# A change to a kernel

A Trainium2 kernel in Tile for eight cores. Each change is traced through the code before it is run; then its result is given, and at the end why.

## The inputs

From the reference program:

~~~python
D_MODEL = 2048
BATCH = 1
SEQ = 256
DEPTH = 2
N_A = DEPTH // 2
N_B = DEPTH - N_A
POOL_WINDOWS = (2, 4, 8, 16)
N_POOL_GROUPS = len(POOL_WINDOWS)
POOL_GROUP = D_MODEL // N_POOL_GROUPS
N_DIFF_HEADS = D_MODEL // 256
DIFF_HEAD_DIM = D_MODEL // N_DIFF_HEADS // 2
V_HEAD_DIM = 2 * DIFF_HEAD_DIM
ROT_DIM = DIFF_HEAD_DIM // 4
ROPE_THETA = 500000.0
Q_BLOCK = 128
D_FF = -(-8 * D_MODEL // (3 * 256)) * 256
EPS = 1e-6
kernel_name = "yoco_pool_diffattn_hybrid"
_drawn_inputs = setup_float32
def setup_float32(seed: int = 0) -> dict:
    key = jax.random.key(0)
    ks = jax.random.split(key, 20)
    f32 = jnp.float32
    D = D_MODEL
    def gain(k, shape):
        return 1.0 + 0.05 * jax.random.normal(k, shape, f32)
    return {
        "x": jax.random.normal(ks[0], (BATCH, SEQ, D), f32),
        "norm_mix_pre": gain(ks[1], (DEPTH, D)),
        "norm_mix_post": gain(ks[2], (DEPTH, D)),
        "norm_ffn_pre": gain(ks[3], (DEPTH, D)),
        "norm_ffn_post": gain(ks[4], (DEPTH, D)),
        "w_pool": jax.random.normal(ks[5], (N_A, N_POOL_GROUPS, POOL_GROUP, POOL_GROUP), f32) * POOL_GROUP ** -0.5,
        "pool_scale": 1.0 + 0.1 * jax.random.normal(ks[6], (N_A, D), f32),
        "kv_norm": gain(ks[7], (D,)),
        "w_kv": jax.random.normal(ks[8], (D, 2 * D), f32) * D ** -0.5,
        "w_q": jax.random.normal(ks[9], (N_B, D, D), f32) * D ** -0.5,
        "lambda_q1": 0.1 * jax.random.normal(ks[10], (N_B, DIFF_HEAD_DIM), f32),
        "lambda_k1": 0.1 * jax.random.normal(ks[11], (N_B, DIFF_HEAD_DIM), f32),
        "lambda_q2": 0.1 * jax.random.normal(ks[12], (N_B, DIFF_HEAD_DIM), f32),
        "lambda_k2": 0.1 * jax.random.normal(ks[13], (N_B, DIFF_HEAD_DIM), f32),
        "subln_gain": gain(ks[14], (N_B, V_HEAD_DIM)),
        "w_o": jax.random.normal(ks[15], (N_B, D, D), f32) * D ** -0.5,
        "w_ffn_gate": jax.random.normal(ks[16], (DEPTH, D, D_FF), f32) * D ** -0.5,
        "w_ffn_up": jax.random.normal(ks[17], (DEPTH, D, D_FF), f32) * D ** -0.5,
        "w_ffn_down": jax.random.normal(ks[18], (DEPTH, D_FF, D), f32) * D_FF ** -0.5,
    }
def setup_float32(seed=0):
    import zlib
    import numpy as np
    out = dict(_drawn_inputs(seed))
    spreads = {}
    factors = {}
    for name, (base, spread) in spreads.items():
        noise = np.random.default_rng([zlib.crc32(name.encode()), seed]).standard_normal(out[name].shape)
        drawn = base * np.exp(spread * noise) if base else spread * noise
        out[name] = __import__('jax').numpy.asarray(drawn.astype(out[name].dtype))
    for name, factor in factors.items():
        out[name] = (out[name] * factor).astype(out[name].dtype)
    return out
def setup_inputs():
    return {k: jnp.asarray(v).astype(jnp.bfloat16) for k, v in setup_float32(0).items()}
~~~

## The kernel

This version passes the check below. Parts that the changes do not touch are left out, as marked.

~~~python
import math
from contextlib import ExitStack
import ml_dtypes
import numpy as np
import concourse.bass as bass
from concourse import mybir
from concourse.replica_groups import CoreAddress, get_dma_mask_from_physical, logical_to_physical_core_id
BF = mybir.dt.bfloat16
F32 = mybir.dt.float32
I32 = mybir.dt.int32
AF = mybir.ActivationFunctionType
ALU = mybir.AluOpType
AX = mybir.AxisListType
D = 2048
S = 256
NC = 8
KC = 16
FF = 704
EPS = 1e-6
WINDOWS = (2, 4, 8, 16)
LAMBDA_INIT = 0.8 - 0.6 * math.exp(-0.3)
GROUPS = [list(range(8))]
def input_shard_spec():
    eight = ("core_a", "core_b", "hbm")
    return {
        "w_ffn_gate": (None, None, eight),
        "w_ffn_up": (None, None, eight),
        "w_ffn_down": (None, eight, None),
        "w_q": (None, None, eight),
        "w_o": (None, eight, None),
    }
# ... lines 32 to 65 left out
def _f32_consts():
    inv = 500000.0 ** (-np.arange(0, 32, 2, dtype=np.float64) / 32)
    ang = np.arange(S, dtype=np.float64)[None, :] * inv[:, None]
    cos = np.ones((128, S))
    sin = np.zeros((128, S))
    cos[0:16] = np.cos(ang)
    cos[16:32] = np.cos(ang)
    sin[0:16] = np.sin(ang)
    sin[16:32] = np.sin(ang)
    return np.concatenate([cos, sin], axis=1).astype(np.float32)
_ROUTES = {}
# ... lines 77 to 93 left out
class Order:
    def __init__(self):
        self.now = 0.0
        self.events = {}
        self.tasks = []
        self.free = {"g": [0, 1, 2, 3, 4, 5], "y": [0], "st": [0]}
    def add(self, prio, gen):
        self.tasks.append({"prio": prio, "at": 0.0, "event": None, "bank": None, "gen": gen, "give": None})
    def drive(self, gen):
        give = None
        while True:
            try:
                step = gen.send(give)
            except StopIteration:
                return
            give = self.free[step[1]].pop(0) if step[0] == "acq" else None
            if step[0] == "rel":
                self.free[step[1]].append(step[2])
            elif step[0] == "set":
                self.events[step[1]] = step[2]
            elif step[0] == "wait":
                return
    def ready(self, t):
        if t["event"] is not None:
            if t["event"] not in self.events:
                return False
            t["at"], t["event"] = max(t["at"], self.events[t["event"]]), None
        return t["bank"] is None or bool(self.free[t["bank"]])
    def run(self):
        while self.tasks:
            ready = [t for t in self.tasks if self.ready(t)]
            assert ready, [(t["event"], t["bank"]) for t in self.tasks]
            due = [t for t in ready if t["at"] <= self.now]
            if not due:
                self.now = min(t["at"] for t in ready)
                continue
            t = min(due, key=lambda t: t["prio"])
            if t["bank"] is not None:
                t["give"], t["bank"] = self.free[t["bank"]].pop(0), None
            give, t["give"] = t["give"], None
            try:
                step = t["gen"].send(give)
            except StopIteration:
                self.tasks.remove(t)
                continue
            if step[0] == "pe":
                self.now += step[1]
                t["at"] = self.now
            elif step[0] == "lat":
                t["at"] = self.now + step[1]
            elif step[0] == "set":
                self.events[step[1]] = self.now + step[2]
            elif step[0] == "acq":
                t["bank"] = step[1]
            elif step[0] == "rel":
                self.free[step[1]].append(step[2])
            else:
                t["event"] = step[1]
def kernel(tc, ins, outs):
# ... lines 153 to 157 left out
    with ExitStack() as st:
        const = st.enter_context(tc.sbuf_pool(name="const", bufs=1))
# ... lines 160 to 162 left out
        hb = [const.tile([128, 8, 256], BF, name=f"hb{h}") for h in range(2)]
        rin = [const.tile([128, 2048], BF, name=f"rin{h}") for h in range(2)]
# ... lines 165 to 174 left out
MM = 66
AG_PIECES = ((0, 4), (4, 8), (8, 16))
NSEM = 6 * len(AG_PIECES) + 6 * 4 + 2 + 14
SCALE = 128.0 ** -0.5
def v3(ap):
    return ap.rearrange("p (k t) -> p k t", t=16)
class Kernel:
    def __init__(self, tc, ins, outs, pid, const, wpool, work, psum, hb, rin, cc, sems, bfc_d, f32c_d, ptab_d):
        self.__dict__.update(locals())
        self.nc = tc.nc
        self.last_pe = None
        self.inc = 16
    def mm(self, out, lhsT, rhs, start, stop, **kw):
        self.last_pe = self.nc.tensor.matmul(out, lhsT=lhsT, rhs=rhs, start=start, stop=stop, **kw)
    def bank(self, cls):
        i = yield ("acq", cls)
        tag = f"{cls}{i}"
        return self.psum.tile([128, 512], F32, name=tag, tag=tag, bufs=1), ("rel", cls, i)
    def wt(self, shape, dt, name, tag=None, bufs=1):
        return self.work.tile(shape, dt, name=name, tag=tag or name, bufs=bufs)
    def rsqrt(self, out, ms, tmp, scale=1.0):
        p = ms.shape[0]
        self.nc.scalar.activation(tmp, ms, AF.Ln, bias=self.eps[0:p, :], scale=scale)
        self.nc.scalar.activation(out, tmp, AF.Exp, scale=-0.5)
    def load(self, out, in_, after=None):
        d = self.nc.sync.dma_start(out=out, in_=in_)
        if after is not None:
            self.tc.add_manual_dep(
                d.ins, after.ins.name,
                mybir.DependencyInfo(mybir.DependencyClass.Sync, mybir.DependencyReason.DATA), reason="paced load",
            )
        return d
# ... lines 207 to 219 left out
    def settle(self, keep):
        for entry in [e for e in self.sent[: len(self.sent) - keep] if e[1] == e[3]]:
            self.sent.remove(entry)
            local, n, srcs, _ = entry
            self.cc.wait_inc(local, n, acquire_for_writing=srcs, block_collective=True)
    def send_ag(self, h, hs, k0, k1, key):
        if k0 == 0:
            self.settle(1)
            self.sent.append([next(self.sems), 0, [hs[:]], 16 * len(AG_PIECES)])
            self.ag_entry = self.sent[-1]
        self.ag_entry[1] += 16
        sem = next(self.sems)
        a, b = 16 * k0, 16 * k1
        self.exchange(sem, self.ag_entry[0], lambda d: hs[:, a:b], lambda r: self.hb[h][:, r, a:b])
        self.pending[key] = (sem, self.hb[h][:, :, a:b])
    def send_a2a(self, h, src, c, key):
        if key[:-1] not in self.a2a:
            self.settle(1)
# ... lines 238 to 248 left out
    def arrive(self, key):
        sem, ap = self.pending.pop(key)
        self.cc.wait_inc(sem, 16, acquire=[ap])
    def setup(self):
        nc, const, wpool, ins, pid = self.nc, self.const, self.wpool, self.ins, self.pid
        self.pending, self.sent, self.a2a = {}, [], {}
        self.xo = const.tile([64, D], BF, name="xo")
        self.ptab = const.tile([64, 256], BF, name="ptab_s")
        nc.scalar.preload_act_table_set("natural_log_exp_and_others")
        sA = nc.s_assert_within(
            nc.sync.snap((pid > 0) * (pid * 16 - 16)), 0, 96,
            skip_runtime_bounds_check_because="pid is in 0..7, so the start is 0 or 16 * (pid - 1)",
        )
        self.load(self.xo[0:32, :], ins["x"][0, bass.ds(sA, 32), :])
        self.load(self.xo[32:64, :], ins["x"][0, bass.ds(pid * 16 + 112, 32), :])
        self.load(self.ptab[:], self.ptab_d[bass.ds(pid * 64, 64), :])
        g1t = const.tile([128, 128], BF, name="g1t")
        bfc = const.tile([128, 1552], BF, name="bfc_s")
        nc.scalar.dma_start(out=bfc[:, 0:144], in_=self.bfc_d[:, 0:144])
        for i, n in enumerate(["norm_mix_pre", "norm_mix_post", "norm_ffn_pre", "norm_ffn_post"]):
            nc.scalar.dma_start(out=g1t[32 * i : 32 * i + 32, :], in_=ins[n][:, :].rearrange("l (k p) -> (l k) p", p=128))
        g2t = const.tile([32, 128], BF, name="g2t")
        nc.gpsimd.dma_start(out=g2t[16:32, :], in_=ins["pool_scale"][0, :].rearrange("(k p) -> k p", p=128))
        nc.gpsimd.dma_start(out=g2t[0:16, :], in_=ins["kv_norm"][:].rearrange("(k p) -> k p", p=128))
        f32c = const.tile([128, 512], F32, name="f32c_s")
        gtok = const.tile([128, 256], BF, name="gtok")
# ... lines 275 to 279 left out
        for g in range(4):
            t = self.sm()
            self.load(t[:].rearrange("p (k n) -> p k n", k=4), ins["w_pool"][0, g, :, :].rearrange("(k p) n -> p k n", p=128))
            self.wp.append(t[:].rearrange("p (k n) -> p k n", k=4))
        self.gu = {0: [None] * 8, 1: [None] * 8}
        self.wd = {}
        self.wdz = const.tile([128, 2, 2048], BF, name="wdz")
        self.load_gu(0, 0)
        self.load_gu(0, 1)
        self.eps = const.tile([128, 1], F32, name="eps")
        self.ones = const.tile([128, 128], F32, name="ones")
        self.blk = const.tile([128, 128], F32, name="blk")
        self.acts = [const.tile([128, 6, 128], BF, name=f"act{h}") for h in range(2)]
        nc.vector.memset(self.eps[:], EPS)
        nc.vector.memset(self.ones[:], 1.0 / D)
        for a in self.acts:
            nc.gpsimd.memset(a[0:64, 0, :], 0.0)
        nc.gpsimd.memset(self.wdz[0:64, :, :], 0.0)
        ps = self.psum.tile([128, 512], F32, name="g5", tag="g5", bufs=1)
        self.mm(ps[:, 0:128], g1t[:], self.ident, True, True)
        self.mm(ps[:, 128:160], g2t[:], bfc[0:32, 0:32], True, True)
        self.G = const.tile([128, 160], F32, name="G")
        nc.vector.tensor_copy(self.G[:], ps[:, 0:160])
        self.xT = [const.tile([128, 256], F32, name=f"xT{h}") for h in range(2)]
        self.sxx = [const.tile([128, 16], F32, name=f"sxx{h}") for h in range(2)]
        self.xgp = [const.tile([128, 256], F32, name=f"xgp{h}") for h in range(2)]
    def setup_late(self):
        nc, const, ins = self.nc, self.const, self.ins
        nc.gpsimd.dma_start(out=self.bfc[:, 144:1552], in_=self.bfc_d[:, 144:1552])
        nc.gpsimd.dma_start(out=self.f32c[:], in_=self.f32c_d[:, :])
        for j in range(8):
            src = ins["norm_ffn_post"][1, 256 * j : 256 * j + 256].partition_broadcast(16)
            nc.gpsimd.dma_start(out=self.gtok[16 * j : 16 * j + 16, :], in_=src)
    def lambdas(self):
        nc, const, ins = self.nc, self.const, self.ins
        g3t = const.tile([6, 128], BF, name="g3t")
        nc.gpsimd.dma_start(out=g3t[0:2, :], in_=ins["subln_gain"][0, :].rearrange("(k p) -> k p", p=128))
        for i, n in enumerate(["lambda_q1", "lambda_k1", "lambda_q2", "lambda_k2"]):
            nc.gpsimd.dma_start(out=g3t[2 + i : 3 + i, :], in_=ins[n][:, :])
        yield ("lat", 0)
        ps, rel = yield from self.bank("g")
        self.mm(ps[:, 0:6], g3t[:], self.bfc[0:6, 0:6], True, True)
        G = const.tile([128, 6], F32, name="G3")
        nc.vector.tensor_copy(G[:], ps[:, 0:6])
        lp = const.tile([128, 2], F32, name="lp")
        lv = G[:, 2:6].rearrange("p (a b) -> p a b", b=2)
        nc.vector.tensor_tensor(lp[:].unsqueeze(2), lv[:, :, 0:1], lv[:, :, 1:2], ALU.mult)
        self.mm(ps[:, 8:10], self.ones[:], lp[:], True, True)
        le = const.tile([128, 2], F32, name="le")
        nc.scalar.activation(le[:], ps[:, 8:10], AF.Exp, scale=float(D))
        yield rel
        self.nlam = const.tile([128, 1], F32, name="nlam")
        nc.vector.tensor_tensor(self.nlam[:], le[:, 1:2], le[:, 0:1], ALU.subtract)
        nc.vector.tensor_scalar(self.nlam[:], self.nlam[:], -LAMBDA_INIT, None, ALU.add)
        self.subg = const.tile([128, 2], F32, name="subg")
        nc.vector.tensor_scalar(self.subg[:], G[:, 0:2], 1.0 - LAMBDA_INIT, None, ALU.mult)
        nc.vector.tensor_copy(self.blk[:], self.bfc[:, 400:528])
    def gain(self, vec, l=0):
        i = {"mix_pre": 0, "mix_post": 32, "ffn_pre": 64, "ffn_post": 96, "kv": 128, "pool": 144}[vec] + 16 * l
        return self.G[:, i : i + 16]
    def sm(self):
        return self.wpool.tile([128, 2048], BF, name="sm", tag="sm", bufs=8)
    def load_gu(self, l, kp, after=None):
        t = self.wpool.tile([128, 2, 1408], BF, name="gu", tag="gu", bufs=8)
        for i, n in enumerate(("w_ffn_gate", "w_ffn_up")):
            src = self.ins[n][l, 256 * kp : 256 * kp + 256, :].rearrange("(k p) n -> p k n", p=128)
            self.load(t[:, :, FF * i : FF * i + FF], src, after)
        self.gu[l][kp] = t
    def load_wd(self, l, c, after=None):
        t = self.wpool.tile([128, 5, 512], BF, name="wd", tag="wd", bufs=4)
        w = self.ins["w_ffn_down"][l, 64:704, 512 * c : 512 * c + 512]
        self.load(t[:], w.rearrange("(k p) n -> p k n", p=128), after)
        if c == 0:
            self.load(self.wdz[64:128, l, :], self.ins["w_ffn_down"][l, 0:64, :], after)
        self.wd[l, c] = t
    def loads(self):
        ins, pid = self.ins, self.pid
        q = ins["w_q"][0, :, :].rearrange("(k p) n -> p k n", p=128)
        k = ins["w_kv"][:, bass.ds(pid * 256, 256)].rearrange("(k p) n -> p k n", p=128)
        v = ins["w_kv"][:, bass.ds(pid * 256 + 2048, 256)].rearrange("(k p) n -> p k n", p=128)
        self.wqkv = {}
        for half in range(2):
            for n, src, g in (("q", q, self.gain("mix_pre", 1)), ("k", k, self.gain("kv")), ("v", v, self.gain("kv"))):
                t = self.sm()
                t3 = t[:].rearrange("p (k n) -> p k n", k=8)
                self.load(t3, src[:, 8 * half : 8 * half + 8, :], self.last_pe)
                self.wqkv[n, half] = (t3, g[:, 8 * half : 8 * half + 8])
                yield ("lat", 1800)
                yield ("set", "w%s%d" % (n, half), 2500)
        self.wo = []
        for i in range(2):
            t = self.sm()
            self.load(t[:], ins["w_o"][0, 128 * i : 128 * i + 128, :], self.last_pe)
            self.wo.append(t)
            yield ("lat", 2200)
        yield ("set", "wo", 2500)
        for kp in range(8):
            self.load_gu(1, kp, self.last_pe)
            yield ("set", "gu1_%d" % kp, 5000)
            yield ("lat", 3000)
        for c in range(4):
            self.load_wd(1, c, self.last_pe)
            yield ("set", "wd1_%d" % c, 5000)
            yield ("lat", 3000)
    def scale_weights(self):
        for half in range(2):
            for n in "qkv":
                yield ("wait", "w%s%d" % (n, half))
                t3, g = self.wqkv[n, half]
                for k in range(8):
                    self.nc.vector.tensor_scalar(t3[:, k, :], t3[:, k, :], g[:, k : k + 1], None, ALU.mult)
                    if k % 2:
                        yield ("lat", 300)
                yield ("set", "s%s%d" % (n, half), 100)
    def pool(self):
        nc, const, xo = self.nc, self.const, self.xo
        ssq = const.tile([64, 3], F32, name="ssq")
# ... lines 397 to 404 left out
        r0 = const.tile([64, 2], F32, name="r0")
# ... lines 406 to 408 left out
        mixT = const.tile([128, 16, 32], BF, name="mixT")
        sums = []
        for b in range(2):
            ps, rel = yield from self.bank("g")
            for kk in range(8):
                k = 8 * b + kk
                self.mm(ps[:, 64 * kk : 64 * kk + 64], xo[:, 128 * k : 128 * k + 128], pv[:, k // 4, :], True, True)
            pr = ps[:].rearrange("p (k c) -> p k c", k=8)
            nc.vector.tensor_tensor(
                mixT[:, 8 * b : 8 * b + 8, :], pr[:, :, 0:32],
                self.gain("mix_pre", 0)[:, 8 * b : 8 * b + 8].unsqueeze(2).to_broadcast([128, 8, 32]), ALU.mult,
            )
            for h in range(2):
                nc.scalar.copy(v3(self.xT[h][:])[:, 8 * b : 8 * b + 8, :], pr[:, :, 32 + 16 * h : 48 + 16 * h])
            yield rel
        for h in range(2):
            x3 = v3(self.xT[h][:])
            nc.vector.tensor_tensor(v3(self.xgp[h][:]), x3, self.gain("ffn_pre", 0).unsqueeze(2).to_broadcast([128, 16, 16]), ALU.mult)
            sq = self.wt([128, 16, 16], F32, "psq", bufs=2)
            nc.scalar.activation(sq[:], x3, AF.Square)
            rd = self.wt([128, 16], F32, "prd", bufs=2)
            nc.vector.tensor_reduce(rd[:], sq[:].rearrange("p k t -> p t k"), AX.X, ALU.add)
            sums.append(rd)
        self.yp = const.tile([128, 16, 32], F32, name="yp")
        ps, rel = yield from self.bank("g")
        for g in range(4):
            for f in range(4 * g, 4 * g + 4):
                for c4 in range(4):
                    self.mm(
                        ps[:, 32 * f : 32 * f + 32], self.wp[g][:, c4, 128 * (f % 4) : 128 * (f % 4) + 128],
                        mixT[:, 4 * g + c4, :], c4 == 0, c4 == 3,
                    )
            nc.vector.tensor_tensor(
                self.yp[:, 4 * g : 4 * g + 4, :], ps[:, 128 * g : 128 * g + 128].rearrange("p (k t) -> p k t", t=32),
                self.gain("pool")[:, 4 * g : 4 * g + 4].unsqueeze(2).to_broadcast([128, 4, 32]), ALU.mult,
            )
            if g == 0:
                p, prel = yield from self.bank("y")
                for h in range(2):
                    self.mm(p[:, 16 * h : 16 * h + 16], self.ones[:], sums[h][:], True, True)
                    nc.scalar.copy(self.sxx[h][:], p[:, 16 * h : 16 * h + 16])
                yield prel
            yield ("set", "yp%d" % g, 0)
            yield ("wait", "stop")
        yield rel
    def prep(self, h, g_pre):
        nc = self.nc
        x3 = v3(self.xT[h][:])
        sq = self.wt([128, 16, 16], F32, "psq", bufs=2)
        nc.scalar.activation(sq[:], x3, AF.Square)
        rd = self.wt([128, 16], F32, "prd", bufs=2)
        nc.vector.tensor_reduce(rd[:], sq[:].rearrange("p k t -> p t k"), AX.X, ALU.add)
        p, rel = yield from self.bank("y")
        self.mm(p[:, 0:16], self.ones[:], rd[:], True, True)
        nc.scalar.copy(self.sxx[h][:], p[:, 0:16])
        yield rel
        if g_pre is not None:
            nc.vector.tensor_tensor(v3(self.xgp[h][:]), x3, g_pre.unsqueeze(2).to_broadcast([128, 16, 16]), ALU.mult)
    def chain(self, h, key, g_post, g_pre, out_key, next_pre, pool=False):
        nc = self.nc
        x3 = v3(self.xT[h][:])
        S4 = self.wt([128, 3, 16, 16], F32, "S4%d" % h)
        yg = self.wt([128, 256], F32, "yg%d" % h)
        ygp = self.wt([128, 256], F32, "ygp%d" % h) if g_pre is not None else yg
        yg3, ygp3 = v3(yg[:]), v3(ygp[:])
        rd = self.wt([128, 4, 48], F32, "rd%d" % h)
        y = sb = None
        def stat(c, sb):
            self.mm(sb[:, 0:48], self.ones[:], rd[:, c, :], c == 0, c == 3)
        for c in range(4):
            ks = slice(4 * c, 4 * c + 4)
            if pool:
                yield ("wait", "yp%d" % c)
                yc = self.yp[:, ks, 16 * h : 16 * h + 16]
            else:
                yield ("wait", key + str(c))
                if y is None:
                    y, yrel = yield from self.bank("y")
                self.arrive(key + str(c))
                for k in range(4 * c, 4 * c + 4):
                    self.mm(y[:, 16 * k : 16 * k + 16], self.rin[h][:, 128 * k : 128 * k + 128], self.sel16, True, True)
                yc = v3(y[:, 0:256])[:, ks, :]
            if c:
                if sb is None:
                    sb, srel = yield from self.bank("g" if pool else "st")
                stat(c - 1, sb)
            yield ("pe", 140)
            def bc(g):
                return g[:, ks].unsqueeze(2).to_broadcast([128, 4, 16])
            nc.vector.tensor_tensor(yg3[:, ks, :], yc, bc(g_post), ALU.mult)
            nc.scalar.activation(S4[:, 0, ks, :], yc, AF.Square)
            nc.vector.tensor_tensor(S4[:, 2, ks, :], x3[:, ks, :], yg3[:, ks, :], ALU.mult)
            nc.scalar.activation(S4[:, 1, ks, :], yg3[:, ks, :], AF.Square)
            nc.vector.tensor_reduce(
                rd[:, c, :].rearrange("p (s t) -> p s t", s=3), S4[:, :, ks, :].rearrange("p s k t -> p s t k"), AX.X, ALU.add
            )
            if g_pre is not None:
                nc.vector.tensor_tensor(ygp3[:, ks, :], yg3[:, ks, :], bc(g_pre), ALU.mult)
        if y is not None:
            yield yrel
        yield ("lat", 1100)
        stat(3, sb)
        yield ("pe", 130)
        r1 = self.wt([128, 16], F32, "r1%d" % h)
        r2 = self.wt([128, 16], F32, "r2%d" % h)
        tmp = self.wt([128, 16], F32, "rtmp%d" % h)
        a = self.wt([128, 16], F32, "ra%d" % h)
        self.rsqrt(r1[:], sb[:, 0:16], tmp[:])
        nc.vector.tensor_tensor(a[:], sb[:, 16:32], r1[:], ALU.mult)
        nc.vector.scalar_tensor_tensor(a[:], sb[:, 32:48], 2.0, a[:], ALU.mult, ALU.add)
        nc.vector.tensor_tensor(a[:], a[:], r1[:], ALU.mult)
        nc.vector.tensor_tensor(a[:], a[:], self.sxx[h][:], ALU.add)
        self.rsqrt(r2[:], a[:], tmp[:])
        yield srel
        def bt(r, n=16):
            return r[:].unsqueeze(1).to_broadcast([128, n, 16])
        t = self.wt([128, 256], F32, "xn%d" % h)
        src = self.xgp[h] if g_pre is not None else self.xT[h]
        nc.vector.tensor_tensor(v3(t[:]), ygp3, bt(r1), ALU.mult)
        nc.vector.tensor_tensor(t[:], t[:], src[:], ALU.add)
        hs = self.wt([128, 256], BF, "hs", bufs=4)
        for i, (k0, k1) in enumerate(AG_PIECES):
            d = nc.vector.tensor_tensor(v3(hs[:])[:, k0:k1, :], v3(t[:])[:, k0:k1, :], bt(r2, k1 - k0), ALU.mult)
            self.last_hs = d
            self.send_ag(h, hs, k0, k1, out_key + str(i))
            yield ("set", out_key + str(i), (4600, 5800, 8200)[i])
        if pool:
            yield ("wait", "stop")
        yield ("lat", 1800)
        if g_pre is not None:
            nc.vector.tensor_tensor(yg3, yg3, bt(r1), ALU.mult)
            nc.vector.tensor_tensor(self.xT[h][:], self.xT[h][:], yg[:], ALU.add)
        else:
            nc.vector.tensor_copy(self.xT[h][:], t[:])
        yield ("set", "x_" + out_key, 400)
        if next_pre != "final":
            yield ("lat", 600)
            yield from self.prep(h, next_pre)
    BANKS = (
        (FF - 64, 0, 128, 256),
        (384, 512, FF + 64, FF + 192),
        (FF + 320, FF + 448, FF + 576),
    )
    def hview(self, h, k):
        return self.hb[h][:, :, 16 * k : 16 * k + 16]
    def gu_evac(self, h, bi, p, s):
        nc, a = self.nc, self.acts[h]
        p3 = p[:].rearrange("p (b t) -> p b t", t=128)
        lo, hi = slice(0, 64), slice(64, 128)
        if bi == 2:
            nc.vector.tensor_tensor(a[:, 3:6, :], s[:, 3:6, :], p3[:, 0:3, :], ALU.mult)
            return
        n = 4 if bi == 0 else 2
        e = self.wt([128, 4, 128], F32, "sig")
        e = e[:, 0:n, :]
        nc.scalar.activation(e, p3[:, 0:n, :], AF.Exp, scale=-1.0)
        nc.scalar.activation(e, e, AF.Ln, bias=1.0)
        nc.scalar.activation(e, e, AF.Exp, scale=-1.0)
        if bi == 0:
            nc.vector.tensor_tensor(s[lo, 1:4, :], p3[hi, 1:4, :], e[hi, 1:4, :], ALU.mult)
            nc.vector.tensor_tensor(s[hi, 0:3, :], p3[lo, 1:4, :], e[lo, 1:4, :], ALU.mult)
            nc.vector.tensor_tensor(s[hi, 5, :], p3[lo, 0, :], e[lo, 0, :], ALU.mult)
            nc.vector.tensor_tensor(a[hi, 0, :], s[hi, 0, :], p3[hi, 0, :], ALU.mult)
        else:
            nc.vector.tensor_tensor(s[lo, 4:6, :], p3[hi, 0:2, :], e[hi, 0:2, :], ALU.mult)
            nc.vector.tensor_tensor(s[hi, 3:5, :], p3[lo, 0:2, :], e[lo, 0:2, :], ALU.mult)
            nc.vector.tensor_tensor(a[:, 1:3, :], s[:, 1:3, :], p3[:, 2:4, :], ALU.mult)
    def gu_mm(self, l, h, p, bi, k, start, stop):
        t = self.gu[l][k // 2]
        for j, o in enumerate(self.BANKS[bi]):
            self.mm(
                p[:, 128 * j : 128 * j + 128], t[:, k % 2, o : o + 128], self.hview(h, k), start and j == 0, stop,
                skip_group_check=True,
            )
    def ffn(self, l, h, in_key, out_key, phases, bank_split=False):
        s = self.wt([128, 6, 128], F32, "silu%d" % h)
        banks, rels = [None] * 3, [None] * 3
        arrived = 0
        groups = [(0,), (1, 2)] if bank_split else [(0, 1, 2)]
        for grp in groups:
            for k0, k1 in phases:
                if grp[0] == 0:
                    for i, (a, b) in enumerate(AG_PIECES):
                        if i == arrived and a < k1:
                            yield ("wait", in_key + str(i))
                            self.arrive(in_key + str(i))
                            arrived += 1
                for kp in range(k0 // 2, k1 // 2):
                    yield ("wait", "gu%d_%d" % (l, kp))
                for bi in grp:
                    if banks[bi] is None:
                        banks[bi], rels[bi] = yield from self.bank("g")
                    n = len(self.BANKS[bi])
                    for j, o in enumerate(self.BANKS[bi]):
                        for k in range(k0, k1):
                            t = self.gu[l][k // 2]
                            self.mm(
                                banks[bi][:, 128 * j : 128 * j + 128], t[:, k % 2, o : o + 128], self.hview(h, k),
                                k == 0 and j == 0, k == 15, skip_group_check=True,
                            )
                        yield ("pe", (k1 - k0) * MM)
                    if k1 == 16:
                        self.gu_evac(h, bi, banks[bi], s)
                        yield rels[bi]
        yield ("lat", 900)
        for c in range(4):
            yield ("wait", "wd%d_%d" % (l, c))
            p, rel = yield from self.bank("g")
            for kc in range(6):
                w = self.wd[l, c][:, kc - 1, :] if kc else self.wdz[:, l, 512 * c : 512 * c + 512]
                self.mm(p[:], self.acts[h][:, kc, :], w, kc == 0, kc == 5)
                if kc % 2:
                    yield ("pe", 8 * MM)
            d = self.wt([128, 512], BF, "dnp", bufs=12)
            if c % 2:
                nc_op = self.nc.vector.tensor_copy(d[:], p[:])
            else:
                nc_op = self.nc.scalar.copy(d[:], p[:])
            yield rel
            self.send_a2a(h, d, c, out_key + str(c))
            yield ("set", out_key + str(c), 3800)
    def attention(self, h, in_key, out_key):
        nc = self.nc
        nk = h + 1
        yield ("wait", in_key + "0")
        p, prel = yield from self.bank("g")
        pvv, vrel = yield from self.bank("g")
        for i, (k0, k1) in enumerate(AG_PIECES):
            yield ("wait", in_key + str(i))
            self.arrive(in_key + str(i))
            for n, dst, o in (("q", p, 0), ("k", p, 256), ("v", pvv, 0)):
                if i in (0, 2):
                    yield ("wait", "s%s%d" % (n, k0 // 8))
                w = self.wqkv[n, k0 // 8][0]
                for j in range(2):
                    for k in range(k0, k1):
                        self.mm(
                            dst[:, o + 128 * j : o + 128 * j + 128], w[:, k % 8, 128 * j : 128 * j + 128], self.hview(h, k),
                            k == 0 and j == 0 and n != "k", k == 15, skip_group_check=True,
                        )
                    yield ("pe", (k1 - k0) * MM)
        qs = self.wt([128, 512], BF, "qs%d" % h)
        nc.scalar.copy(qs[:], p[:])
        vT = self.wt([128, 256], BF, "vT%d" % h)
        nc.vector.tensor_copy(vT[:], pvv[:, 0:256])
        yield ("lat", 800)
        pr, rrel = yield from self.bank("g")
        self.mm(pr[:], self.rot, qs[:], True, True)
        for j in range(2):
            self.mm(pvv[:, 256 + 128 * j : 384 + 128 * j], vT[:, 128 * j : 128 * j + 128], self.ident, True, True)
        yield ("pe", 8 * MM)
        t1 = self.wt([128, 4, 128], F32, "t1%d" % h)
        t2 = self.wt([128, 4, 128], F32, "t2%d" % h)
        cb = self.cosT[:, 128 * h : 128 * h + 128].unsqueeze(1).to_broadcast([128, 4, 128])
        sb = self.sinT[:, 128 * h : 128 * h + 128].unsqueeze(1).to_broadcast([128, 4, 128])
# ... lines 664 to 674 left out
        ps, rel = yield from self.bank("g")
# ... lines 676 to 700 left out
        pt, rel = yield from self.bank("g")
# ... lines 702 to 708 left out
        po, rel = yield from self.bank("g")
        for c in range(2):
            for b in range(nk):
# ... lines 712 to 714 left out
                )
        yield ("pe", 2 * nk * MM)
        oT = self.wt([128, 2, 128], BF, "oT%d" % h)
        for c in range(2):
# ... lines 719 to 721 left out
        yield rel
        yield ("lat", 600)
        pq, rel = yield from self.bank("g")
        for c in range(2):
            self.mm(pq[:, 0:1], osq[:, 128 * c : 128 * c + 128], self.ones[:, 0:1], c == 0, c == 1)
        yield ("pe", 300)
        ro = self.wt([128, 2], F32, "ro%d" % h)
        self.rsqrt(ro[:, 0:1], pq[:, 0:1], ro[:, 1:2], scale=float(D) / 256.0)
        yield rel
        yield ("wait", "wo")
        for c in range(4):
            pd, rel = yield from self.bank("g")
            for kc in range(2):
                self.mm(pd[:], oT[:, kc, :], self.wo[kc][:, 512 * c : 512 * c + 512], kc == 0, kc == 1)
            yield ("pe", 8 * MM)
            d = self.wt([128, 512], BF, "dnp", bufs=12)
            if c % 2:
                nc.vector.tensor_scalar(d[:], pd[:], ro[:, 0:1], None, ALU.mult)
            else:
                nc.scalar.activation(d[:], pd[:], AF.Copy, scale=ro[:, 0:1])
            yield rel
            self.send_a2a(h, d, c, out_key + str(c))
            yield ("set", out_key + str(c), 3800)
    def x_tok(self, h, key):
        nc = self.nc
        yield ("wait", "x_" + key)
        xz = self.wt([128, 2, 1152], BF, "xz")
        nc.gpsimd.memset(xz[:], 0.0)
        self.xtk[h] = self.const.tile([128, 256], F32, name=f"xtk{h}")
        x4 = self.xT[h][:].rearrange("p (j u t) -> p u j t", u=2, t=16)
        for u in range(2):
            nc.vector.tensor_copy(xz[:, u, :].rearrange("p (j c) -> p j c", c=144)[:, :, 0:16], x4[:, u, :, :])
        yield ("lat", 2500)
        p, rel = yield from self.bank("y")
        for u in range(2):
            for j in range(8):
                self.mm(
                    p[:, 128 * u : 128 * u + 128], xz[:, u, 128 * j : 128 * j + 128], self.ident, j == 0, j == 7,
                )
            yield ("pe", 8 * MM)
        nc.scalar.copy(self.xtk[h][:], p[:, 0:256])
        yield rel
    def final(self, h, key):
        nc = self.nc
        yield ("wait", key + "0")
        p, rel = yield from self.bank("y")
        shift = self.bfc[:, 528:1552].rearrange("p (j m) -> p j m", j=8)
        for c in range(4):
            yield ("wait", key + str(c))
            self.arrive(key + str(c))
            for j in (2 * c, 2 * c + 1):
                self.mm(p[:, 0:256], shift[:, j, :], self.rin[h][:, 256 * j : 256 * j + 256], j == 0, j == 7)
            yield ("pe", 4 * MM)
        sq = self.wt([128, 256], F32, "fsq", tag="t2%d" % h)
        fs = self.wt([128, 1], F32, "fs")
        nc.scalar.activation(sq[:], p[:, 0:256], AF.Square, accum_out=fs[:])
        pg = self.wt([128, 256], F32, "pg", tag="t1%d" % h)
        nc.vector.tensor_tensor(pg[:], p[:, 0:256], self.gtok[:], ALU.mult)
        yield ("lat", 700)
        yield rel
        pm, rel = yield from self.bank("st")
        self.mm(pm[:, 0:1], self.blk[:], fs[:], True, True)
        yield ("pe", 200)
        r = self.wt([128, 2], F32, "fr")
        self.rsqrt(r[:, 0:1], pm[:, 0:1], r[:, 1:2])
        yield rel
        ob = self.wt([128, 256], BF, "ob", bufs=2)
        nc.vector.scalar_tensor_tensor(ob[:], pg[:], r[:, 0:1], self.xtk[h][:], ALU.mult, ALU.add)
        sem = next(self.sems)
        local = next(self.sems)
        self.exchange(sem, local, lambda d: ob[:], lambda r: self.hb[h][:, r, :], only0=True)
        self.sent.append([local, 16, [ob[:]], 16])
        self.cc.wait_inc(sem, 16, acquire=[self.hb[h][:]])
        for j in range(8):
            dst = self.outs[0][0, 128 * h : 128 * h + 128, 256 * j : 256 * j + 256].rearrange("(R t) c -> t R c", t=16)
            eng = nc.sync if j % 2 else nc.scalar
            eng.dma_start(out=dst, in_=self.hb[h][16 * j : 16 * j + 16, :, :])
    def build(self):
        self.xtk = {}
        self.kT = self.const.tile([128, 2, 256], BF, name="kT")
        self.vt = [self.const.tile([128, 256], BF, name=f"vt{h}") for h in range(2)]
        self.setup()
        g = self.gain
        order = Order()
        ffn0 = g("ffn_post", 0)
        pool = self.pool()
        chains = [
            self.chain(h, None, g("mix_post", 0), g("ffn_pre", 0), n, None, pool=True) for h, n in ((0, "agA0_"), (1, "agB0_"))
        ]
        for c in chains:
            order.drive(c)
        for gi in range(4):
            order.drive(pool)
            for h in range(2):
                order.drive(chains[h])
                if gi == 3:
                    self.load_gu(0, 2 + h, self.last_hs)
        order.drive(pool)
        for c in chains:
            order.drive(c)
        for i in range(3):
            order.events["agB0_%d" % i] += 2500
        for kp in range(4, 8):
            self.load_gu(0, kp, self.last_hs)
        for kp in range(8):
            order.events["gu0_%d" % kp] = max(0, kp - 1) * 2300
        order.events["agA0_0"] = 0
        for c in range(4):
            self.load_wd(0, c)
            order.events["wd0_%d" % c] = 16000 + 2300 * c
        self.setup_late()
        order.add(2, self.lambdas())
        def loads():
            yield ("lat", 24000)
            gen = self.loads()
            yield from gen
        order.add(9, loads())
        order.add(8, self.scale_weights())
        order.add(4, self.ffn(0, 0, "agA0_", "raA0_", [(2 * i, 2 * i + 2) for i in range(8)]))
        order.add(5, self.ffn(0, 1, "agB0_", "raB0_", AG_PIECES, bank_split=True))
        order.add(0, self.chain(0, "raA0_", ffn0, None, "agA1_", g("ffn_pre", 1)))
        order.add(1, self.chain(1, "raB0_", ffn0, None, "agB1_", g("ffn_pre", 1)))
        order.add(2, self.attention(0, "agA1_", "raA1_"))
        order.add(3, self.attention(1, "agB1_", "raB1_"))
        order.add(0, self.chain(0, "raA1_", g("mix_post", 1), g("ffn_pre", 1), "agA2_", "final"))
        order.add(1, self.chain(1, "raB1_", g("mix_post", 1), g("ffn_pre", 1), "agB2_", "final"))
        order.add(6, self.ffn(1, 0, "agA2_", "raA2_", AG_PIECES))
        order.add(7, self.ffn(1, 1, "agB2_", "raB2_", AG_PIECES))
        order.add(6, self.x_tok(0, "agA2_"))
        order.add(7, self.x_tok(1, "agB2_"))
        order.add(0, self.final(0, "raA2_"))
        order.add(1, self.final(1, "raB2_"))
        order.run()
        self.settle(0)
~~~

## The check

Each version is built for the chip and then run in the instruction-level simulator with its race detector on. The run must end, and the outputs must be finite and agree with the reference within bounds. A version can fail by a data race, a semaphore race, a deadlock, NaN or inf, wrong values, a read of memory that it has not written, or a refusal by the build. The simulator fills memory that was never written with NaN and refuses most reads of bytes that still belong to an earlier tile. Tile gives a tile its slot at its first write; tiles of one tag take their slots in the order in which the code first writes them, while other ready work may be reordered; a deadlock over slots is found when the kernel is built. The race detector takes semaphore waits and drains, with what follows from them, as order. Queue order serves between TensorE's matmuls and transposes, except in the row-tile case below; on another engine it does not order a compute instruction's write after an earlier compute instruction's read, whatever the distance. It also counts as data races, when nothing orders them, two engines on one PSUM bank and 32-partition quadrant, reads included; two matmuls from different row tiles of one tiling mode into one bank and quadrant; and two Pool instructions in which different Q7 cores both read or both write the same 16 partitions, the cores being counted from each operand's start partition. A wait on an engine's compute instruction covers its earlier compute instructions. Most reads of SBUF or PSUM bytes last written under another tensor's name are refused, padding included.

## Change 1, to the kernel above

~~~diff
--- before.py
+++ after.py
@@ -292,6 +292,8 @@
         self.acts = [const.tile([128, 6, 128], BF, name=f"act{h}") for h in range(2)]
         nc.vector.memset(self.eps[:], EPS)
         nc.vector.memset(self.ones[:], 1.0 / D)
+        self.onesb = const.tile([128, 128], BF, name="onesb")
+        nc.vector.memset(self.onesb[:], 1.0 / D)
         for a in self.acts:
             nc.gpsimd.memset(a[0:64, 0, :], 0.0)
         nc.gpsimd.memset(self.wdz[0:64, :, :], 0.0)
@@ -316,7 +318,7 @@
         nc.gpsimd.dma_start(out=g3t[0:2, :], in_=ins["subln_gain"][0, :].rearrange("(k p) -> k p", p=128))
         for i, n in enumerate(["lambda_q1", "lambda_k1", "lambda_q2", "lambda_k2"]):
             nc.gpsimd.dma_start(out=g3t[2 + i : 3 + i, :], in_=ins[n][:, :])
-        yield ("lat", 0)
+        yield ("lat", 30000)
         ps, rel = yield from self.bank("g")
         self.mm(ps[:, 0:6], g3t[:], self.bfc[0:6, 0:6], True, True)
         G = const.tile([128, 6], F32, name="G3")
@@ -442,15 +444,13 @@
                 self.yp[:, 4 * g : 4 * g + 4, :], ps[:, 128 * g : 128 * g + 128].rearrange("p (k t) -> p k t", t=32),
                 self.gain("pool")[:, 4 * g : 4 * g + 4].unsqueeze(2).to_broadcast([128, 4, 32]), ALU.mult,
             )
-            if g == 0:
-                p, prel = yield from self.bank("y")
-                for h in range(2):
-                    self.mm(p[:, 16 * h : 16 * h + 16], self.ones[:], sums[h][:], True, True)
-                    nc.scalar.copy(self.sxx[h][:], p[:, 16 * h : 16 * h + 16])
-                yield prel
-            yield ("set", "yp%d" % g, 0)
-            yield ("wait", "stop")
-        yield rel
+        p, prel = yield from self.bank("y")
+        for h in range(2):
+            self.mm(p[:, 16 * h : 16 * h + 16], self.ones[:], sums[h][:], True, True)
+            nc.scalar.copy(self.sxx[h][:], p[:, 16 * h : 16 * h + 16])
+        yield prel
+        yield rel
+        yield ("set", "yp", 0)
     def prep(self, h, g_pre):
         nc = self.nc
         x3 = v3(self.xT[h][:])
@@ -467,47 +467,46 @@
     def chain(self, h, key, g_post, g_pre, out_key, next_pre, pool=False):
         nc = self.nc
         x3 = v3(self.xT[h][:])
-        S4 = self.wt([128, 3, 16, 16], F32, "S4%d" % h)
+        S4 = self.wt([128, 3, 16, 16], BF, "S4%d" % h)
         yg = self.wt([128, 256], F32, "yg%d" % h)
         ygp = self.wt([128, 256], F32, "ygp%d" % h) if g_pre is not None else yg
         yg3, ygp3 = v3(yg[:]), v3(ygp[:])
-        rd = self.wt([128, 4, 48], F32, "rd%d" % h)
         y = sb = None
-        def stat(c, sb):
-            self.mm(sb[:, 0:48], self.ones[:], rd[:, c, :], c == 0, c == 3)
-        for c in range(4):
-            ks = slice(4 * c, 4 * c + 4)
+        pieces = ((0, 8), (8, 16)) if pool else tuple((4 * c, 4 * c + 4) for c in range(4))
+        def stat(k0, k1):
+            for k in range(k0, k1):
+                self.mm(sb[:, 0:48], self.onesb[:], S4[:, :, k, :], k == 0, k == 15)
+        for c, (k0, k1) in enumerate(pieces):
+            ks = slice(k0, k1)
             if pool:
-                yield ("wait", "yp%d" % c)
+                if c == 0:
+                    yield ("wait", "yp")
                 yc = self.yp[:, ks, 16 * h : 16 * h + 16]
             else:
                 yield ("wait", key + str(c))
                 if y is None:
                     y, yrel = yield from self.bank("y")
                 self.arrive(key + str(c))
-                for k in range(4 * c, 4 * c + 4):
+                for k in range(k0, k1):
                     self.mm(y[:, 16 * k : 16 * k + 16], self.rin[h][:, 128 * k : 128 * k + 128], self.sel16, True, True)
                 yc = v3(y[:, 0:256])[:, ks, :]
             if c:
                 if sb is None:
                     sb, srel = yield from self.bank("g" if pool else "st")
-                stat(c - 1, sb)
-            yield ("pe", 140)
+                stat(*pieces[c - 1])
+            yield ("pe", 260)
             def bc(g):
-                return g[:, ks].unsqueeze(2).to_broadcast([128, 4, 16])
+                return g[:, ks].unsqueeze(2).to_broadcast([128, k1 - k0, 16])
             nc.vector.tensor_tensor(yg3[:, ks, :], yc, bc(g_post), ALU.mult)
             nc.scalar.activation(S4[:, 0, ks, :], yc, AF.Square)
             nc.vector.tensor_tensor(S4[:, 2, ks, :], x3[:, ks, :], yg3[:, ks, :], ALU.mult)
             nc.scalar.activation(S4[:, 1, ks, :], yg3[:, ks, :], AF.Square)
-            nc.vector.tensor_reduce(
-                rd[:, c, :].rearrange("p (s t) -> p s t", s=3), S4[:, :, ks, :].rearrange("p s k t -> p s t k"), AX.X, ALU.add
-            )
             if g_pre is not None:
                 nc.vector.tensor_tensor(ygp3[:, ks, :], yg3[:, ks, :], bc(g_pre), ALU.mult)
         if y is not None:
             yield yrel
-        yield ("lat", 1100)
-        stat(3, sb)
+        yield ("lat", 700)
+        stat(*pieces[-1])
         yield ("pe", 130)
         r1 = self.wt([128, 16], F32, "r1%d" % h)
         r2 = self.wt([128, 16], F32, "r2%d" % h)
@@ -524,10 +523,13 @@
             return r[:].unsqueeze(1).to_broadcast([128, n, 16])
         t = self.wt([128, 256], F32, "xn%d" % h)
         src = self.xgp[h] if g_pre is not None else self.xT[h]
-        nc.vector.tensor_tensor(v3(t[:]), ygp3, bt(r1), ALU.mult)
-        nc.vector.tensor_tensor(t[:], t[:], src[:], ALU.add)
         hs = self.wt([128, 256], BF, "hs", bufs=4)
         for i, (k0, k1) in enumerate(AG_PIECES):
+            if i < 2:
+                kk = slice(k0, k1) if i == 0 else slice(k0, 16)
+                n = kk.stop - kk.start
+                nc.vector.tensor_tensor(v3(t[:])[:, kk, :], ygp3[:, kk, :], bt(r1, n), ALU.mult)
+                nc.vector.tensor_tensor(v3(t[:])[:, kk, :], v3(t[:])[:, kk, :], v3(src[:])[:, kk, :], ALU.add)
             d = nc.vector.tensor_tensor(v3(hs[:])[:, k0:k1, :], v3(t[:])[:, k0:k1, :], bt(r2, k1 - k0), ALU.mult)
             self.last_hs = d
             self.send_ag(h, hs, k0, k1, out_key + str(i))
@@ -551,16 +553,12 @@
     )
     def hview(self, h, k):
         return self.hb[h][:, :, 16 * k : 16 * k + 16]
-    def gu_evac(self, h, bi, p, s):
+    def gate_evac(self, h, bi, p, s):
         nc, a = self.nc, self.acts[h]
         p3 = p[:].rearrange("p (b t) -> p b t", t=128)
         lo, hi = slice(0, 64), slice(64, 128)
-        if bi == 2:
-            nc.vector.tensor_tensor(a[:, 3:6, :], s[:, 3:6, :], p3[:, 0:3, :], ALU.mult)
-            return
         n = 4 if bi == 0 else 2
-        e = self.wt([128, 4, 128], F32, "sig")
-        e = e[:, 0:n, :]
+        e = self.wt([128, 4, 128], F32, "sig", bufs=2)[:, 0:n, :]
         nc.scalar.activation(e, p3[:, 0:n, :], AF.Exp, scale=-1.0)
         nc.scalar.activation(e, e, AF.Ln, bias=1.0)
         nc.scalar.activation(e, e, AF.Exp, scale=-1.0)
@@ -572,14 +570,12 @@
         else:
             nc.vector.tensor_tensor(s[lo, 4:6, :], p3[hi, 0:2, :], e[hi, 0:2, :], ALU.mult)
             nc.vector.tensor_tensor(s[hi, 3:5, :], p3[lo, 0:2, :], e[lo, 0:2, :], ALU.mult)
-            nc.vector.tensor_tensor(a[:, 1:3, :], s[:, 1:3, :], p3[:, 2:4, :], ALU.mult)
-    def gu_mm(self, l, h, p, bi, k, start, stop):
-        t = self.gu[l][k // 2]
-        for j, o in enumerate(self.BANKS[bi]):
-            self.mm(
-                p[:, 128 * j : 128 * j + 128], t[:, k % 2, o : o + 128], self.hview(h, k), start and j == 0, stop,
-                skip_group_check=True,
-            )
+    def up_evac(self, h, bi, p, s):
+        a, p3 = self.acts[h], p[:].rearrange("p (b t) -> p b t", t=128)
+        if bi == 1:
+            self.nc.vector.tensor_tensor(a[:, 1:3, :], s[:, 1:3, :], p3[:, 2:4, :], ALU.mult)
+        elif bi == 2:
+            self.nc.vector.tensor_tensor(a[:, 3:6, :], s[:, 3:6, :], p3[:, 0:3, :], ALU.mult)
     def ffn(self, l, h, in_key, out_key, phases, bank_split=False):
         s = self.wt([128, 6, 128], F32, "silu%d" % h)
         banks, rels = [None] * 3, [None] * 3
@@ -607,8 +603,10 @@
                                 k == 0 and j == 0, k == 15, skip_group_check=True,
                             )
                         yield ("pe", (k1 - k0) * MM)
+                        if k1 == 16 and (bi, j) in ((0, 3), (1, 1)):
+                            self.gate_evac(h, bi, banks[bi], s)
                     if k1 == 16:
-                        self.gu_evac(h, bi, banks[bi], s)
+                        self.up_evac(h, bi, banks[bi], s)
                         yield rels[bi]
         yield ("lat", 900)
         for c in range(4):
@@ -760,6 +758,7 @@
                 )
             yield ("pe", 8 * MM)
         nc.scalar.copy(self.xtk[h][:], p[:, 0:256])
+        yield ("set", "xtk%d" % h, 0)
         yield rel
     def final(self, h, key):
         nc = self.nc
@@ -772,6 +771,7 @@
             for j in (2 * c, 2 * c + 1):
                 self.mm(p[:, 0:256], shift[:, j, :], self.rin[h][:, 256 * j : 256 * j + 256], j == 0, j == 7)
             yield ("pe", 4 * MM)
+        yield ("wait", "xtk%d" % h)
         sq = self.wt([128, 256], F32, "fsq", tag="t2%d" % h)
         fs = self.wt([128, 1], F32, "fs")
         nc.scalar.activation(sq[:], p[:, 0:256], AF.Square, accum_out=fs[:])
@@ -794,7 +794,7 @@
         self.cc.wait_inc(sem, 16, acquire=[self.hb[h][:]])
         for j in range(8):
             dst = self.outs[0][0, 128 * h : 128 * h + 128, 256 * j : 256 * j + 256].rearrange("(R t) c -> t R c", t=16)
-            eng = nc.sync if j % 2 else nc.scalar
+            eng = nc.sync if j % 2 or not h else nc.scalar
             eng.dma_start(out=dst, in_=self.hb[h][16 * j : 16 * j + 16, :, :])
     def build(self):
         self.xtk = {}
@@ -808,17 +808,12 @@
         chains = [
             self.chain(h, None, g("mix_post", 0), g("ffn_pre", 0), n, None, pool=True) for h, n in ((0, "agA0_"), (1, "agB0_"))
         ]
-        for c in chains:
-            order.drive(c)
-        for gi in range(4):
-            order.drive(pool)
+        order.drive(pool)
+        for step in range(3):
             for h in range(2):
                 order.drive(chains[h])
-                if gi == 3:
+                if step == 1:
                     self.load_gu(0, 2 + h, self.last_hs)
-        order.drive(pool)
-        for c in chains:
-            order.drive(c)
         for i in range(3):
             order.events["agB0_%d" % i] += 2500
         for kp in range(4, 8):
@@ -835,9 +830,9 @@
             yield ("lat", 24000)
             gen = self.loads()
             yield from gen
-        order.add(9, loads())
-        order.add(8, self.scale_weights())
-        order.add(4, self.ffn(0, 0, "agA0_", "raA0_", [(2 * i, 2 * i + 2) for i in range(8)]))
+        order.add(-2, loads())
+        order.add(-1, self.scale_weights())
+        order.add(4, self.ffn(0, 0, "agA0_", "raA0_", [(2 * i, 2 * i + 2) for i in range(6)] + [(12, 16)]))
         order.add(5, self.ffn(0, 1, "agB0_", "raB0_", AG_PIECES, bank_split=True))
         order.add(0, self.chain(0, "raA0_", ffn0, None, "agA1_", g("ffn_pre", 1)))
         order.add(1, self.chain(1, "raB0_", ffn0, None, "agB1_", g("ffn_pre", 1)))
@@ -847,8 +842,8 @@
         order.add(1, self.chain(1, "raB1_", g("mix_post", 1), g("ffn_pre", 1), "agB2_", "final"))
         order.add(6, self.ffn(1, 0, "agA2_", "raA2_", AG_PIECES))
         order.add(7, self.ffn(1, 1, "agB2_", "raB2_", AG_PIECES))
-        order.add(6, self.x_tok(0, "agA2_"))
-        order.add(7, self.x_tok(1, "agB2_"))
+        order.add(3, self.x_tok(0, "agA2_"))
+        order.add(3, self.x_tok(1, "agB2_"))
         order.add(0, self.final(0, "raA2_"))
         order.add(1, self.final(1, "raB2_"))
         order.run()
~~~

### Trace

1. The diff, in order.
 - setup: new const tile `onesb` [128,128] BF with a vector memset of 1/2048.
 - lambdas: the first `lat` goes from 0 to 30000.
 - pool: the `sxx` matmuls (bank y) move after the g loop; `yp0..3` and the "stop" waits become one `yp` event.
 - chain: `S4` becomes BF, `rd` goes, `stat` runs 16 bf16 matmuls into `sb`, pool pieces are (0,8),(8,16), and `t` is formed in two slices.
 - `gu_evac` is split into `gate_evac` and `up_evac`, `sig` gets bufs=2, `gu_mm` goes; ffn calls the gate part after (bi,j) = (0,3) and (1,1).
 - x_tok sets `xtk%d`; final waits for it while holding bank y; outputs for h=0 all use sync.
 - build: new drive sequence, priorities of loads, scale_weights and x_tok, last phase (12,16).

2. Drive sequence. `order.drive(pool)` takes g0, g1, g2 in turn, with y0 inside g2's hold. It gives all back, sets `yp`, and ends with no wait. `step` 0 takes each chain to `yield ("wait", "yp")`, where `drive` returns. `step` 1 resumes: c=0 writes k 0..7; c=1 acquires a g bank (g3 for h=0, g4 for h=1), then `stat(0,8)`, later `stat(8,16)`, the sends, then "stop". `load_gu(0, 2 + h, self.last_hs)` finds `last_hs` set. `step` 2 runs the rest, prep included, with bank y free. The `agB0_i` events exist before `+= 2500`. The sequence is complete.

3. Are `sxx` and `sums` valid at the new place? `sums` holds two `prd` tiles (bufs=2), written before the yp matmuls; the next `prd` tile is first written in prep, traced at step 2 after the matmuls that read them. `sxx[h]` is first read in the chain's `a` sum, after the pool was driven. The removed "stop" waits were only Python scheduling points, so no hardware wait goes with them. This holds.

4. `stat`. `sb` is a closure variable, set at c=1 before the first call. Non-pool pieces (0,4)..(12,16): `stat(0,4)` at c=1, `stat(4,8)`, `stat(8,12)`, and `stat(12,16)` after the loop. Start is at k=0 and stop at k=15, one group of 16 in columns 0..47. The rhs `S4[:, :, k, :]` is 3 x 16 = 48 per partition; a rhs of several dims into a flat output already appears with `hview` (8 x 16 into 128). Both operands are bf16 in SBUF and the output is fp32 in PSUM. Bank st, or the g bank, stays with one chain until `srel`, so no second `first_mm` falls inside the group; the Trainium skill says such a clear would lose the partial sum.

5. Precision: 1/2048 is exact in bf16. Rounding S4 gives about 2^-9 relative error per term, averaged over 2048 terms accumulated in fp32. The cross term may cancel, but its absolute error stays small beside the mean square. There is no low-precision reduction; the `tensor_reduce` into `rd` is gone. Values stay within the bf16 level of the rest.

6. The slices of `t`: i=0 covers k 0..3; i=1 covers `slice(4, 16)`, so n = 12 and `bt(r1, 12)` has matching shape; i=2 reads k 8..15, already written. `xT` is copied from all of `t` afterwards, and `yg`, `xgp`, `xT` are not changed by another task between the yields, since only chain h and its own prep write them. Closed by the i=1 slice.

7. Gate evacuation in bank 1. After j=1 with k1==16, ScalarE reads `p3[:, 0:2, :]` and VectorE reads the same columns, while j=2 and 3 still write that bank. Is this a bank conflict? The reads and the later matmuls go through one PSUM tile, and Tile orders any same-bank pair of two engines within a tensor, so matmul j=2 waits for the evacuation. Does the later matmul lose bits? `k == 0 and j == 0` is the only start, issued long before, and reads do not alter `has_written`. The Trainium skill allows a synchronised read in the middle of an accumulation group, and these matmuls carry `skip_group_check=True`. Columns 0..255 already have their k=15 contribution. The values read are final.

8. Data flow through `s`. bi=0 writes s[lo,1:4], s[hi,0:3], s[hi,5]; bi=1 writes s[lo,4:6], s[hi,3:5]. `up_evac(1)` reads s[:,1:3], both halves from bi=0. `up_evac(2)` reads s[:,3:6]: lo 3 from bi=0, lo 4 and 5 from bi=1, hi 3 and 4 from bi=1, hi 5 from bi=0. With `bank_split`, group (0,) precedes (1,2). Every part is written first. Each VectorE instruction takes one PSUM input only.

9. Phases (0,2)..(10,12),(12,16): piece 0 arrives at (0,2), piece 1 at k1=6, piece 2 at k1=10; (12,16) waits for `gu0_6` and `gu0_7`. Every k from 0 to 15 appears once, with k=15 in the phase where k1==16. Fine.

10. Space: `onesb` +256 bytes, `sig` +2048, two `S4` -1536 each, two `rd` -768 each. The sum shrinks by 2304 bytes per partition.

11. lambdas at 30000: are `nlam` and `subg` set before attention's Python reads them? Loads start at 24000; `wv1` is set after six steps of 1800 plus 2500, about 37300, and attention(0) must pass `sv1` before its q/k/v end. lambdas, at prio 2 and earlier in the list, is due at 30000 and needs one g bank. At that time ffn(0,1) and attention(0) hold at most a few of six. The exact use is in left-out lines of attention, but they come after the q/k/v loop. `blk` is needed only in final.

12. Loads at priority -2. Tiles of `sm`: wp takes slots 0-3, q0,k0,v0,q1 take 4-7, then k1,v1,wo take the wp slots, whose readers are the pool matmuls already traced. `gu1_0` is issued near 39200; the layer-0 gate and up matmuls (2 x 16 x 11 x 66 ns, about 23 us, paced to 13.8 us by the `gu0` events) are traced by then. `last_pe` always names an earlier matmul, so no cycle arises. scale_weights still runs after its `w` event, and attention after its `s` event.

13. final holds y (a single bank) during `yield ("wait", "xtk%d" % h)`, and x_tok needs y before it sets that event. Can final(h) get y first? Let T be chain h's send. `x_` is set at T+1800+400, so x_tok asks for y at about T+4700. ra..2_0 needs piece 2 at T+8200, the remaining matmuls, `lat` 900, one down block, and 3800: about T+20000 or later. For h=0, chain 1 may hold y from `raB1_0` to `raB1_3`, short of that gap. For h=1, final(0) would have to hold y from T+4700 to T+20000, but it needs only `xtk0` and the `raA2_` pieces, spaced by blocks or the 3000 ns wd loads, about 9 us. So x_tok runs first in both halves; the assert in `run` is not met.

14. `xz` has one slot: x_tok(1)'s memset waits for x_tok(0)'s matmuls, which need only y, released by tasks that do not depend on x_tok(1). The exchanges keep their count and semaphores; each arrival wait is traced after its send, and `settle` still precedes `hs` and `dnp` reuse. Outputs on sync read `hb` after the wait.

15. Weighing: no fault was found. The riskiest access is the mid-bank read of bank 1 in step 7, closed by Tile's same-bank ordering on one tile and by the start flag at k == 0, j == 0 only. Next is the y-bank hold of step 13, closed by T+4700 against T+20000. The version is expected to pass.

Verdict before the run: it passes the check (chance of passing: 83 in 100).

### Result

The version passed the check.

## Why change 1 passed

A near version read memory that it had not written, or went out of bounds:

~~~text
concourse.bass_interp.WorkerFailure: Worker process crashed during simulation: 1 (exit code 1), 2 (exit code 1), 7 (exit code 1)
Worker 1 raised RuntimeError: Attempt to read data for sbuf tensor xtk0_15375 (id: 171) accessed memory that's uninitialized
(The other workers' errors are in this exception's `raised`, and on stderr.)
~~~

From that version to this one:

~~~diff
--- before.py
+++ after.py
@@ -759,4 +759,5 @@
             yield ("pe", 8 * MM)
         nc.scalar.copy(self.xtk[h][:], p[:, 0:256])
+        yield ("set", "xtk%d" % h, 0)
         yield rel
     def final(self, h, key):
@@ -771,4 +772,5 @@
                 self.mm(p[:, 0:256], shift[:, j, :], self.rin[h][:, 256 * j : 256 * j + 256], j == 0, j == 7)
             yield ("pe", 4 * MM)
+        yield ("wait", "xtk%d" % h)
         sq = self.wt([128, 256], F32, "fsq", tag="t2%d" % h)
         fs = self.wt([128, 1], F32, "fs")
@@ -841,6 +843,6 @@
         order.add(6, self.ffn(1, 0, "agA2_", "raA2_", AG_PIECES))
         order.add(7, self.ffn(1, 1, "agB2_", "raB2_", AG_PIECES))
-        order.add(6, self.x_tok(0, "agA2_"))
-        order.add(7, self.x_tok(1, "agB2_"))
+        order.add(3, self.x_tok(0, "agA2_"))
+        order.add(3, self.x_tok(1, "agB2_"))
         order.add(0, self.final(0, "raA2_"))
         order.add(1, self.final(1, "raB2_"))
~~~

The easiest place to break is `xtk`. The tile is written by `nc.scalar.copy(self.xtk[h][:], p[:, 0:256])` in `x_tok` and read in `final` by the `scalar_tensor_tensor` into `ob`. `Order.run` decides which is traced first, and Tile can only make a read wait for a write already traced.

The near version's message names `xtk0_15375` as uninitialized. The tile existed, so `x_tok(0)` had passed its first part, but the copy had not been traced. Once `x_tok` holds the only y bank it copies before giving it back, and `final` holds that bank before its read. So `final(0)` must have taken y first. The likely reason is priority 6: `ffn(1, 0)` stands earlier at the same priority, and every attention and chain outranks both.

Two changes hold it. `("set", "xtk%d" % h, 0)` with the matching wait puts the copy before the read. `order.add(3, self.x_tok(...))` has `x_tok` picked ahead of the FFNs, which use no y bank themselves, so that it takes y before `final` does. The wait alone, in the near version's order, would have `final` hold y while `x_tok` needs it, tripping the assert in `run` (not run). The rule comes from the code and the message. The kernel before the change also lacked the wait; only its schedule order protected it.

On a chip. No chip run of this version is shown, and a pass in the simulator leaves that open.

The trace in hindsight. Step 13 found the decisive hazard but closed it on too little. "x_tok asks for y at about T+4700" is only the earliest moment; `run` picks by priority, and the near version, with the same delays, traced the read first. The move from 6 and 7 to 3 is never mentioned there, and step 15 ranks the bank-1 read as riskier. Step 6 is false at "`xT` is copied from all of `t` afterwards": that is the `else` branch only; with `g_pre` given, `xT` has `yg` added. Its "only chain h and its own prep write them" also leaves out `pool`, which writes `xT` and `xgp` but has ended before the chains resume. Step 14 is too broad at "released by tasks that do not depend on x_tok(1)": `final(1)` also holds y and waits for `xtk1`, and only the schedule order keeps it after `x_tok(0)`. The remaining numbers recount: 2304 bytes saved, 37300, 39200. The result settles the mid-bank read of step 7 for the simulator and the slot timing guessed in step 12 for the build. Step 11 rested partly on left-out attention lines.

To carry over. When priorities or delays in a trace-time scheduler change, check that every tile's writer is traced before its reader by an explicit event. If the reader holds a bank while waiting, also check that the writer gets that bank first by priority, since earliest due times do not show it.
